# A change to a kernel

A Trainium2 kernel in Tile for eight cores. Each change is traced through the code before it is run; then its result is given, and at the end why.

## The inputs

From the reference program:

~~~python
D_MODEL = 2048
BATCH = 1
SEQ = 256
DEPTH = 2
PLE_DIM = 256
MIX_WIDTH = D_MODEL
DN_WIDTH = MIX_WIDTH // 2
HG_WIDTH = MIX_WIDTH - DN_WIDTH
DN_HEAD_DIM = 128
DN_HEADS = DN_WIDTH // DN_HEAD_DIM
HG_HEAD_DIM = 128
HG_HEADS = HG_WIDTH // HG_HEAD_DIM
CONV_WIDTH = 4
DN_CHUNK = 64
HG_CHUNK = 64
NORM_EPS = 1e-6
L2_EPS = 1e-6
SPLITS = (3 * DN_WIDTH, DN_WIDTH, DN_HEADS, DN_HEADS, HG_WIDTH, HG_WIDTH, HG_WIDTH, HG_WIDTH)
IN_WIDTH = sum(SPLITS)
kernel_name = "hybrid_gdn_hgrn2_parallel_heads"
_drawn_inputs = setup_float32
def setup_float32(seed: int = 0) -> dict:
    key = jax.random.key(0)
    ks = jax.random.split(key, 16)
    f32 = jnp.float32
    x = jax.random.normal(ks[0], (BATCH, SEQ, D_MODEL), f32)
    p = jax.random.normal(ks[1], (DEPTH, BATCH, SEQ, PLE_DIM), f32)
    norm_w = 1.0 + 0.02 * jax.random.normal(ks[2], (DEPTH, D_MODEL), f32)
    w_in = jax.random.normal(ks[3], (DEPTH, D_MODEL, IN_WIDTH), f32) * D_MODEL ** -0.5
    dn_conv_w = jax.random.normal(ks[4], (DEPTH, CONV_WIDTH, 3 * DN_WIDTH), f32) * CONV_WIDTH ** -0.5
    dn_A_log = jnp.log(jax.random.uniform(ks[5], (DEPTH, DN_HEADS), f32, 1.0, 16.0))
    dt = jnp.exp(jax.random.uniform(ks[6], (DEPTH, DN_HEADS), f32, np.log(1e-3), np.log(1e-1)))
    dn_dt_bias = dt + jnp.log(-jnp.expm1(-dt))
    dn_norm_w = 1.0 + 0.02 * jax.random.normal(ks[7], (DEPTH, DN_HEAD_DIM), f32)
    hg_lb_logits = 0.5 * jax.random.normal(ks[8], (DEPTH, HG_WIDTH), f32)
    hg_norm_w = 1.0 + 0.02 * jax.random.normal(ks[9], (DEPTH, HG_HEAD_DIM), f32)
    w_out = jax.random.normal(ks[10], (DEPTH, MIX_WIDTH, D_MODEL), f32) * MIX_WIDTH ** -0.5
    w_ple_up = jax.random.normal(ks[11], (DEPTH, PLE_DIM, D_MODEL), f32) * PLE_DIM ** -0.5
    w_ple_gate = jax.random.normal(ks[12], (DEPTH, D_MODEL, D_MODEL), f32) * D_MODEL ** -0.5
    final_norm_w = 1.0 + 0.02 * jax.random.normal(ks[13], (D_MODEL,), f32)
    return {"x": x, "p": p, "norm_w": norm_w, "w_in": w_in, "dn_conv_w": dn_conv_w,
            "dn_A_log": dn_A_log, "dn_dt_bias": dn_dt_bias, "dn_norm_w": dn_norm_w,
            "hg_lb_logits": hg_lb_logits, "hg_norm_w": hg_norm_w, "w_out": w_out,
            "w_ple_up": w_ple_up, "w_ple_gate": w_ple_gate, "final_norm_w": final_norm_w}
def setup_float32(seed=0):
    import zlib
    import numpy as np
    out = dict(_drawn_inputs(seed))
    spreads = {}
    factors = {'norm_w': 2.826,
     'dn_norm_w': 6.296,
     'hg_lb_logits': 3.452,
     'hg_norm_w': 6.043,
     'final_norm_w': 2.774}
    for name, (base, spread) in spreads.items():
        noise = np.random.default_rng([zlib.crc32(name.encode()), seed]).standard_normal(out[name].shape)
        drawn = base * np.exp(spread * noise) if base else spread * noise
        out[name] = __import__('jax').numpy.asarray(drawn.astype(out[name].dtype))
    for name, factor in factors.items():
        out[name] = (out[name] * factor).astype(out[name].dtype)
    return out
def setup_inputs():
    return {k: jnp.asarray(v).astype(jnp.bfloat16) for k, v in setup_float32(0).items()}
~~~

## The kernel

This version passes the check below. Parts that the changes do not touch are left out, as marked.

~~~python
from concourse import mybir
import concourse.bass as bass
import contextlib
F32 = mybir.dt.float32
BF = mybir.dt.bfloat16
I32 = mybir.dt.int32
ALU = mybir.AluOpType
ACT = mybir.ActivationFunctionType
ALL = ("core_a", "core_b", "hbm")
GROUPS = [list(range(8))]
EPS = 1e-6
SYNC = mybir.DependencyInfo(mybir.DependencyClass.Sync, mybir.DependencyReason.DATA)
def input_shard_spec():
# ... lines 14 to 20 left out
        "final_norm_w": (ALL,),
# ... lines 22 to 27 stand in the diff
class Thread:
    def __init__(self, gen, prio, t):
        self.gen, self.prio, self.t, self.req = gen, prio, t, None
class Sched:
# ... lines 32 to 35 left out
    def add(self, gen, prio=5, t=0.0):
        th = Thread(gen, prio, t)
        self.threads.append(th)
        self.step(th, None)
# ... lines 40 to 58 left out
    def run(self):
        while self.threads:
# ... lines 61 to 99 left out
            e0 = first.req[0]
            s, _, th = min((c for c in cand if c[2].req[0] == e0 and c[0] <= s0 + 0.2), key=lambda c: (c[1], c[0]))
            tok = None
            if len(th.req) > 2 and th.req[2] is not None:
# ... lines 104 to 110 stand in the diff
    ins = {k_: v_[tuple(slice(None) for _ in v_.shape)] for k_, v_ in ins.items()}
# ... lines 112 to 118 stand in the diff
def build(tc, nc, ins, out, es):
    V, S, G, T = nc.vector, nc.scalar, nc.gpsimd, nc.tensor
    cst = es.enter_context(tc.sbuf_pool(name="cst", bufs=1))
    wp = es.enter_context(tc.sbuf_pool(name="wp", bufs=1))
# ... lines 123 to 133 stand in the diff
    xs = sb.tile([128, 2, 2048], BF, name="xs", tag="b8a")
    x_ap = ins["x"][0].rearrange("(t p) d -> p t d", p=128)
    for t in range(2):
        nc.scalar.dma_start(out=xs[:, t, :], in_=x_ap[:, t, :])
# ... lines 138 to 146 left out
    def load_block(l, nm, half=None):
        ks = HALF[half]
        if nm in ("hf", "hi"):
# ... lines 150 to 157 left out
    def load_wide(which, l):
        src = ins["w_out" if which == "wo" else "w_ple_gate"]
# ... lines 160 to 163 left out
    def load_p(l):
        a = nc.sync.dma_start(out=pin[:, l, :, :], in_=ins["p"][l, 0].rearrange("(t p) d -> p t d", p=128))
        wu[l] = wp.tile([128, 2, 256], BF, name=f"wu{l}")
        b = nc.sync.dma_start(out=wu[l][:], in_=ins["w_ple_up"][l].rearrange("(k p) n -> p k n", p=128))
        return [a, b]
    def after(dmas, what):
        for d in dmas:
            tc.add_manual_dep(d.ins, what.ins.name, SYNC, reason="bulk load behind exchange")
# ... lines 172 to 185 left out
    for nm in ("q", "hf", "hi", "hq", "v", "hz", "z"):
        load_block(0, nm)
# ... lines 188 to 193 stand in the diff
        out=wba[1][:], in_=ins["w_in"][1, bass.ds(pid * 256, 256), 4096:4112].rearrange("(c p) n -> p c n", p=128)
    )
    fnw = sb.tile([128, 256], BF, name="fnw")
# ... lines 197 to 201 left out
    one_c, eps_c, eps128_c = cc_[:, 0:1], cc_[:, 1:2], cc_[:, 2:3]
    ones_bf = cst.tile([128, 128], BF, name="ones_bf")
# ... lines 204 to 211 stand in the diff
    G.iota(si[:], pattern=[[0, 128]], base=0, channel_multiplier=1)
    idf = cst.tile([128, 128], F32, name="idf")
    V.tensor_tensor(idf[:], ri[:], si[:], op=ALU.is_equal)
    lm = cst.tile([128, 8, 128], BF, name="lm")
    V.tensor_copy(lm[:, 7, :], idf[:])
    idb = lm[:, 7, :]
# ... lines 218 to 226 left out
    for nm in ("k", "q", "v"):
        xpads[nm] = wk.tile([128, 260], BF, name=f"xpad{nm}")
        V.memset(xpads[nm][:, 0:3], 0.0)
    ss0 = sb.tile([128, 2], F32, name="ss0")
    sqj = sb.tile([128, 2048], BF, name="sqj", tag="Am")
# ... lines 232 to 253 stand in the diff
        yield ("at", 2.2)
        tok = yield ("P", 0.1, "i")
        nps = pi.tile([128, 16], BF, name="nps", tag="i")
        T.transpose(nps[:], vec[0:16, :], lm[0:16, 7, 0:16])
# ... lines 258 to 291 stand in the diff
        else:
            yield ("V", 0.6)
            V.tensor_tensor(
                hT0[:, 4 * q : 4 * q + 4, t * 128 : (t + 1) * 128], tp[:],
                nw0[:, 4 * q : 4 * q + 4].unsqueeze(2).to_broadcast([128, 4, 128]), op=ALU.mult,
# ... lines 297 to 301 left out
    def t_vc():
        yield ("at", 8.8)
        tok = yield ("P", 0.1, "c")
        vps = pc.tile([128, 48], BF, name="vps", tag="c")
        T.transpose(vps[:], vec[:], lm[0:48, 7, 0:48])
        yield ("V", 0.12)
# ... lines 308 to 328 stand in the diff
        yield ("V", 0.14)
        V.tensor_tensor(caus[:], ge[:, 0, :], idb, op=ALU.add)
        yield ("f", ev_lm)
    def t_cm():
# ... lines 333 to 347 stand in the diff
        yield ("f", ev_cm)
    def t_sc():
        m16 = cst.tile([128, 128], I32, name="m16")
# ... lines 351 to 385 left out
        tok = yield ("P", 0.3, "c")
# ... lines 387 to 391 left out
    def t_res():
        yield ("at", 33.0)
        for c in range(2):
            tok = yield ("P", 0.2, "c")
            tp = pc.tile([128, 256], BF, name="tpx", tag="c")
# ... lines 397 to 403 left out
    def layer(l):
        w = W[l]
        E = {}
        def ev(n):
# ... lines 408 to 415 stand in the diff
            evx = X["evx"]
            hk = [evx[:, k % 2, k // 2, :] for k in range(16)]
            rbc = sb.tile([128, 256], F32, name="rbc1")
            rcol = sb.tile([128, 2], F32, name="rcol1")
# ... lines 420 to 428 left out
        A = ctxA.__enter__()
        trig = {}
        def send(cc, slot, dst, src, key, delay=2.9, repeat="R p f -> S p R f"):
            inc = cc.remote_dma_broadcast_einops(dst, src, remote_sem=cc.sems[slot], repeat=repeat)
            trig[key] = cc.last_trigger
            cc.wait_inc(cc.sems[slot], inc, acquire=[dst])
        def t_proj():
            blocks = ["k", "ba", "q", "fi", "hq", "v", "hz", "z"]
            first = []
            for nm in blocks:
                if nm == "ba" and l == 1:
                    continue
                if l == 0:
                    yield ("at", ARR0[nm])
                else:
                    yield ("w", X["arr"][nm])
# ... lines 445 to 455 stand in the diff
                        g, e = kgroups[1]
                        yield ("w", e)
# ... lines 458 to 474 stand in the diff
                            )
# ... lines 476 to 493 stand in the diff
        PR = {"k": 1, "ba": 1, "q": 3, "fi": 2, "hq": 2, "v": 3, "hz": 4, "z": 4}
        def consume(nm, ps, tok):
            if nm in ("k", "q", "v"):
                return t_conv(nm, ps, tok)
# ... lines 498 to 500 left out
        def sigm(src, nm, tok=None, out=None):
            e = wk.tile([128, 256], F32, name=f"e_{nm}")
            yield ("A", 0.3)
# ... lines 504 to 511 stand in the diff
            S.activation(out, e[:], ACT.Exp, scale=-1.0)
# ... lines 513 to 517 left out
        At = wk.tile([128, 384], BF, name="At")
        Pt = wk.tile([128, 384], BF, name="Pt")
        vt = wk.tile([128, 2, 128], BF, name="vt")
        Xf = [None, None]
# ... lines 522 to 529 stand in the diff
            cp = pc.tile([128, 256], F32, name="cp", tag="c")
# ... lines 531 to 534 left out
            sg = wk.tile([128, 256], BF, name=f"s_{nm}")
# ... lines 536 to 569 left out
            xn = kn if nm == "k" else qn
# ... lines 571 to 573 left out
            if nm == "q":
# ... lines 575 to 579 left out
                yield ("w", ev("Dc"))
# ... lines 581 to 590 stand in the diff
                nr = 16
# ... lines 592 to 600 stand in the diff
                yield ("A", 0.31)
                S.activation(rbc[:], rbc[:], ACT.Exp, scale=-0.5)
# ... lines 603 to 618 stand in the diff
                yield ("V", 0.2)
                V.scalar_tensor_tensor(
                    jk2[:], rbc[:, t * 128 : (t + 1) * 128], 1.0, idf[:], op0=ALU.mult, op1=ALU.mult,
# ... lines 622 to 631 stand in the diff
            S.activation(ab[:], bas[:, 1, :], ACT.Abs, bias=dt_c)
            yield ("A", 0.31)
            S.activation(ab[:], ab[:], ACT.Exp, scale=-1.0)
            yield ("A", 0.4)
            S.activation(ab[:], ab[:], ACT.Ln, bias=one_c)
# ... lines 637 to 642 stand in the diff
            yield ("V", 0.6)
            V.tensor_tensor_scan(Sc[:], cc_[:, 0:1].to_broadcast([128, 256]), ab[:], 0.0, op0=ALU.mult, op1=ALU.add)
            scol = wk.tile([128, 2], F32, name="scol")
            for t in range(2):
                jk = wk.tile([128, 128], F32, name="jk")
                yield ("V", 0.2)
                V.scalar_tensor_tensor(
                    jk[:], Sc[:, t * 128 : (t + 1) * 128], 1.0, idf[:], op0=ALU.mult, op1=ALU.mult,
                    accum_out=scol[:, t : t + 1],
                )
            De = wk.tile([128, 384], F32, name="De")
            yield ("V", 0.26)
            V.tensor_scalar(De[:, 0:256], Sc[:], scol[:, 0:1], 0.0, op0=ALU.subtract, op1=ALU.max)
            yield ("V", 0.2)
            V.tensor_scalar(De[:, 256:384], Sc[:, 128:256], scol[:, 1:2], 0.0, op0=ALU.subtract, op1=ALU.max)
            yield ("A", 0.5)
            S.activation(Dc[:], De[:], ACT.Exp, scale=nexpA[:, l : l + 1])
            yield ("w", ev_lm)
            yield ("V", 0.14)
            V.tensor_tensor(Dc[:, 0:128], Dc[:, 0:128], caus[:], op=ALU.mult)
            yield ("V", 0.14)
            V.tensor_tensor(Dc[:, 256:384], Dc[:, 256:384], caus[:], op=ALU.mult)
            yield ("f", ev("Dc"))
        def t_at():
            yield ("w", ev("kn"), ev("beta"))
            kb = wk.tile([128, 256], BF, name="kb")
# ... lines 669 to 676 left out
            V.tensor_tensor(At[:], kkp[:], Dc[:], op=ALU.mult)
# ... lines 678 to 689 stand in the diff
            T.matmul(tps[:], BT[:, 0, :], idb, start=True, stop=True)
            XY = w2.tile([128, 2, 128], BF, name=f"XY{t}")
            yield ("V", 0.2)
            V.tensor_tensor(XY[:, 0, :], idb, tps[:], op=ALU.subtract)
            yield ("f", tok)
# ... lines 695 to 700 stand in the diff
                Tm = wk.tile([128, 128], BF, name=f"Tm{t}")
                yield ("A", 0.16)
                S.activation(Tm[:], tps[:], ACT.Copy)
# ... lines 704 to 720 left out
        ef = wk.tile([128, 2, 128], F32, name="ef")
        hv = wk.tile([128, 2, 128], BF, name="hv")
        nrc = wk.tile([128, 2], F32, name="nrc")
        hkk = wk.tile([128, 2, 128], BF, name="hkk")
        hq = wk.tile([128, 2, 128], BF, name="hq")
        EK = sb.tile([128, 2, 2, 8, 128], BF, name="EK", tag="b8a")
        EE, Kx = EK[:, 0], EK[:, 1]
        Qx = sb.tile([128, 2, 8, 128], BF, name="Qx", tag="Qx")
# ... lines 729 to 747 stand in the diff
            yield ("f", ev("nrc"))
        def t_hf():
            yield ("V", 0.2)
            V.tensor_scalar(ef[:], ef[:], 1e18, None, op0=ALU.min)
            l1 = wk.tile([128, 2, 128], F32, name="l1")
# ... lines 753 to 760 left out
            if l == 1:
                yield ("V", 0.34)
                V.tensor_tensor(ef[:], ef[:], lbb[:].unsqueeze(1).to_broadcast([128, 2, 128]), op=ALU.mult)
                l2 = wk.tile([128, 2, 128], F32, name="l2", tag="sgf")
# ... lines 765 to 775 stand in the diff
                    yield ("go", t_ep(t, half), 2)
            tok = yield ("P", 0.13, "c")
            ktp = pc.tile([128, 2, 128], BF, name="ktp", tag="c")
# ... lines 779 to 783 left out
            else:
                S.activation(hkk[:], ktp[:], ACT.Copy, scale=lbp[:, 0:1])
            yield ("f", tok, ev("hkk"))
# ... lines 787 to 796 stand in the diff
            left[f"E{t}"] -= 1
            if left[f"E{t}"] == 0:
                yield ("f", ev(f"E{t}"))
# ... lines 800 to 802 left out
                V.tensor_tensor(
                    Kx[:, t], EE[:, t], hkk[:, t, :].unsqueeze(1).to_broadcast([128, 8, 128]), op=ALU.mult
# ... lines 805 to 819 stand in the diff
            yield ("V", 0.6)
            V.tensor_tensor(
                Qx[:, t], EE[:, t], hq[:, t, :].unsqueeze(1).to_broadcast([128, 8, 128]), op=ALU.mult
# ... lines 823 to 849 left out
        def t_oh():
# ... lines 851 to 856 left out
            for i in range(8):
                T.matmul(oh[:, 128:256], hv[:, 1, :], Am[:, 1, i, :], start=i == 0, stop=False)
            T.matmul(oh[:, 128:256], hv[:, 0, :], Ax[:], start=False, stop=True)
            yield from t_tail(oh, tok, "h", pg, "g")
# ... lines 861 to 876 stand in the diff
            yield ("A", 0.31)
            S.activation(sq[:], o[:], ACT.Square)
# ... lines 879 to 896 left out
            if which == "h":
                send(A, 0, evyb[:], y[:], "yb")
                yield ("fd", ev("yb"), 2.6)
                if l == 0:
                    after([load_block(1, "k", 0), load_block(1, "k", 1)], trig["yb"])
# ... lines 902 to 909 stand in the diff
# ... lines 910 to 935 left out
# ... lines 936 to 943 stand in the diff
                for t in range(2):
                    T.transpose(tp[:, t * 128 : (t + 1) * 128], pin[:, l, t, kk * 128 : (kk + 1) * 128], idb)
# ... lines 946 to 948 left out
            for c in range(2):
                cs = slice(c * 128, (c + 1) * 128)
                tok = yield ("P", 0.25, "c")
                ups_ = pc.tile([128, 256], F32, name="upp", tag="c")
                for kk in range(2):
                    if l == 0:
                        T.matmul(ups_[:], wu[l][:, kk, cs], pT[:, l, kk, :], start=kk == 0, stop=kk == 1)
# ... lines 956 to 962 stand in the diff
        def t_out():
            held = []
# ... lines 965 to 976 stand in the diff
                cs = slice(c * 128, (c + 1) * 128)
# ... lines 978 to 984 stand in the diff
            hb = wk.tile([128, 256], BF, name=f"hb{c}")
            if l == 0:
                yield ("w", ev_h0)
# ... lines 988 to 997 left out
            V.tensor_tensor(h1[:, c, :], ps[:], h[:, c, :], op=ALU.add)
            yield ("f", tok, ev(f"hh{c}"))
        B = {}
# ... lines 1001 to 1007 stand in the diff
                B["z"] = [sb.tile([128, 8, 258], BF, name=f"evz{t}") for t in range(2)]
# ... lines 1009 to 1025 stand in the diff
                        T.matmul(ps[:], evh[0][:, R, cs], wg[l][:, 2 * R, :], start=R == 0, stop=False)
            yield ("w", ev("h1"))
            for c in range(2):
                cs = slice(c * 128, (c + 1) * 128)
# ... lines 1030 to 1036 stand in the diff
                        T.matmul(ps[:], evh[1][:, R, cs], wg[l][:, 2 * R + 1, :], start=False, stop=R == 7)
                yield ("go", (t_x if l == 0 else t_fin)(c, ps, tok), 0)
# ... lines 1039 to 1044 left out
            hws = [wk.tile([128, 256], BF, name=f"hw{c}") for c in range(2)]
# ... lines 1046 to 1051 stand in the diff
            S.activation(upw[:, c, :], uph[:, c, :], ACT.Copy, scale=nw_c)
# ... lines 1053 to 1059 stand in the diff
            V.tensor_tensor(m_[:], th[:], upw[:, c, :], op=ALU.mult)
            yield ("V", 0.34)
            V.tensor_tensor(hws[c][:], m_[:], huw[:, c, :], op=ALU.add)
# ... lines 1063 to 1071 left out
        def t_b():
            yield ("w", ev("sq0"), ev("sq1"))
            tok = yield ("P", 0.5, "c")
            bss = pc.tile([16, 512], F32, name="bss", tag="c")
            for c in range(2):
# ... lines 1077 to 1083 stand in the diff
            send(B["cc"], 2, X["evb"][:], bsl[:], "b", repeat="R p f -> S (R p) f")
# ... lines 1085 to 1094 left out
        if l == 1:
            hu = sb.tile([128, 2, 256], F32, name="hut")
            of = sb.tile([128, 2, 8, 256], BF, name="of", tag="b8b")
        def t_hu():
            yield ("w", ev("hh0"), ev("hh1"))
            for t in range(2):
                tok = yield ("P", 0.3, "c")
# ... lines 1102 to 1114 stand in the diff
            V.tensor_tensor(m_[:], th[:], uph[:, t, :], op=ALU.mult)
            yield ("V", 0.34)
            V.tensor_tensor(m_[:], m_[:], hu[:, t, :], op=ALU.add)
# ... lines 1118 to 1143 left out
        def t_fin_a(t, evz, sst):
# ... lines 1145 to 1148 left out
                out=out[0, t * 128 : (t + 1) * 128, :], in_=of[:, t].rearrange("p r n -> p (r n)")
# ... lines 1150 to 1156 stand in the diff
            sch.add(t_vc(), 1)
            sch.add(t_sc(), 4)
            sch.add(t_lm(), 4)
            sch.add(t_cm(), 6)
            sch.add(t_res(), 8)
        t0 = 0.0
# ... lines 1163 to 1171 left out
        for t in range(2):
            for half in range(2):
                sch.add(t_am(t, half), 2, t0)
        sch.add(t_ax(), 2, t0)
# ... lines 1176 to 1181 stand in the diff
                sch.add(t_pre(c), 3, t0)
            sch.add(t_b(), 1, t0)
# ... lines 1184 to 1191 left out
~~~

## The check

Each version is built for the chip and then run in the instruction-level simulator with its race detector on. The run must end, and the outputs must be finite and agree with the reference within bounds. A version can fail by a data race, a semaphore race, a deadlock, NaN or inf, wrong values, a read of memory that it has not written, or a refusal by the build. The simulator fills memory that was never written with NaN and refuses most reads of bytes that still belong to an earlier tile. Tile gives a tile its slot at its first write; tiles of one tag take their slots in the order in which the code first writes them, while other ready work may be reordered; a deadlock over slots is found when the kernel is built.

## Change 1, to the kernel above

~~~diff
--- before.py
+++ after.py
@@ -22,6 +22,7 @@
     }
 OFF = {"q": 0, "k": 1024, "v": 2048, "z": 3072, "hq": 4112, "hf": 5136, "hi": 6160, "hz": 7184}
 LAT = 0.15
+ET = mybir.EngineType
 class Ev:
     def __init__(self, t=None):
         self.t = t
@@ -104,7 +105,7 @@
                 tok = Ev()
                 self.rings[th.req[2]][1].append(tok)
             self.clk[e0] = s + th.req[1]
-            th.t = s + th.req[1] + LAT
+            th.t = s + th.req[1] + (th.req[3] if len(th.req) > 3 else LAT)
             self.step(th, tok)
 def kernel(tc, ins, outs):
     nc = tc.nc
@@ -112,7 +113,7 @@
     with contextlib.ExitStack() as es:
         es.enter_context(
             tc.manual_schedule(
-                engines={mybir.EngineType.PE, mybir.EngineType.Activation, mybir.EngineType.DVE}
+                engines={ET.PE, ET.Activation, ET.DVE, ET.Pool}
             )
         )
         build(tc, nc, ins, outs[0], es)
@@ -123,11 +124,11 @@
     sb = es.enter_context(tc.sbuf_pool(name="sb", bufs=1))
     wk = es.enter_context(tc.sbuf_pool(name="wk", bufs=1))
     w2 = es.enter_context(tc.sbuf_pool(name="w2", bufs=2))
-    pm = es.enter_context(tc.psum_pool(name="pm", bufs=2))
+    pm = es.enter_context(tc.psum_pool(name="pm", bufs=4))
     pc = es.enter_context(tc.psum_pool(name="pc", bufs=2))
     pi = es.enter_context(tc.psum_pool(name="pi", bufs=2))
     pg = es.enter_context(tc.psum_pool(name="pg", bufs=2))
-    sch = Sched({"mm": 2, "c": 2, "i": 2, "g": 2})
+    sch = Sched({"mm": 4, "c": 2, "i": 2, "g": 2})
     S.preload_act_table_set("natural_log_exp_and_others")
     vec = sb.tile([48, 128], BF, name="vec")
     nc.sync.dma_start(out=vec[0:16, :], in_=ins["norm_w"][0].rearrange("(k p) -> k p", p=128))
@@ -188,6 +189,7 @@
     xo = sb.tile([128, 2, 256], BF, name="xo")
     nc.sync.dma_start(out=xo[:], in_=x_ap[:, :, bass.ds(pid * 256, 256)])
     load_wide("wo", 0)
+    load_p(0)
     load_wide("wg", 0)
     wba[1] = wp.tile([128, 2, 16], BF, name="wba1")
     nc.sync.dma_start(
@@ -204,8 +206,8 @@
     V.memset(ones_bf[:], 1.0)
     ones_f = cst.tile([128, 128], F32, name="ones_f")
     V.memset(ones_f[:], 1.0)
-    o16_f = cst.tile([128, 128], F32, name="o16_f")
-    V.memset(o16_f[:], 1.0 / 16)
+    o16_b = cst.tile([128, 128], BF, name="o16_b")
+    V.memset(o16_b[:], 1.0 / 16)
     ri = cst.tile([128, 128], I32, name="ri")
     G.iota(ri[:], pattern=[[1, 128]], base=0, channel_multiplier=0)
     si = cst.tile([128, 128], I32, name="si")
@@ -232,22 +234,23 @@
     hT0 = sb.tile([128, 16, 256], BF, name="hT0", tag="b8b")
     nw0 = cst.tile([128, 16], F32, name="nw0")
     rcol0 = sb.tile([128, 2], F32, name="rcol0")
-    dg0 = sb.tile([128, 2, 128], F32, name="dg0")
-    rbc0 = sb.tile([128, 256], F32, name="rbc0")
+    ssh = sb.tile([128, 2, 2], F32, name="ssh")
+    xn_ = sb.tile([128, 2, 2048], BF, name="xn_", tag="xn")
+    ev_xn = [Ev(), Ev()]
     ge = sb.tile([128, 8, 128], BF, name="ge", tag="Qx")
     caus = cst.tile([128, 128], BF, name="caus")
     vc = cst.tile([128, 48], F32, name="vc")
     diag = cst.tile([128, 24, 128], BF, name="diag")
     sc = cst.tile([128, 2, 2], F32, name="sc")
     nexpA = cst.tile([128, 2], F32, name="nexpA")
-    sel = cst.tile([128, 2, 128], F32, name="sel")
+    sel = cst.tile([128, 2, 128], BF, name="sel")
     cm = cst.tile([128, 9, 128], BF, name="cm")
     lbp = cst.tile([128, 2], F32, name="lbp")
     lbb = cst.tile([128, 128], F32, name="lbb")
     h_in = sb.tile([128, 2, 256], F32, name="h_0")
     pT = sb.tile([128, 2, 2, 256], BF, name="pT")
     vpid = nc.vector.partition_id()
-    ev_rbc0, ev_diag, ev_lm, ev_cm, ev_sc, ev_h0 = Ev(), [Ev(), Ev()], Ev(), Ev(), Ev(), Ev()
+    ev_diag, ev_lm, ev_cm, ev_sc, ev_h0 = [Ev(), Ev()], Ev(), Ev(), Ev(), Ev()
     ev_hT = [Ev() for _ in range(4)]
     hT_left = [[2] for _ in range(4)]
     def t_nw():
@@ -258,34 +261,41 @@
         yield ("V", 0.1)
         V.tensor_copy(nw0[:], nps[:])
         yield ("f", tok)
-    def t_sq():
-        for t in range(2):
-            yield ("at", 4.05 if t == 0 else 5.7)
-            yield ("A", 1.9)
-            S.activation(sqj[:], xs[:, t, :], ACT.Square, accum_out=ss0[:, t : t + 1])
+    def t_sq(t):
+        t0 = 4.05 if t == 0 else 5.7
+        yield ("go", t_sqv(t, t0), 0)
+        yield ("at", t0)
+        yield ("A", 1.05)
+        S.activation(sqj[:, 0:1024], xs[:, t, 0:1024], ACT.Square, accum_out=ssh[:, t, 0:1])
+        yield ("w", ev_ss[t])
+        yield ("V", 0.07)
+        V.tensor_tensor(ss0[:, t : t + 1], ssh[:, t, 0:1], ssh[:, t, 1:2], op=ALU.add)
         yield ("A", 0.19)
-        S.activation(rcol0[:], ss0[:], ACT.Ln, scale=1.0 / 2048, bias=eps_c)
+        S.activation(rcol0[:, t : t + 1], ss0[:, t : t + 1], ACT.Ln, scale=1.0 / 2048, bias=eps_c)
         yield ("A", 0.1)
-        S.activation(rcol0[:], rcol0[:], ACT.Exp, scale=-0.5)
-        for t in range(2):
-            yield ("V", 0.2)
-            V.tensor_scalar(dg0[:, t, :], idf[:], rcol0[:, t : t + 1], None, op0=ALU.mult)
-        tok = yield ("P", 0.9, "c")
-        rps = pc.tile([128, 256], F32, name="rps", tag="c")
-        T.matmul(rps[:], ones_f[:], dg0[:].rearrange("p t n -> p (t n)"), start=True, stop=True)
-        yield ("V", 0.34)
-        V.tensor_copy(rbc0[:], rps[:])
-        yield ("f", tok, ev_rbc0)
+        S.activation(rcol0[:, t : t + 1], rcol0[:, t : t + 1], ACT.Exp, scale=-0.5)
+        yield ("V", 0.6)
+        V.tensor_scalar(xn_[:, t, :], xs[:, t, :], rcol0[:, t : t + 1], None, op0=ALU.mult)
+        yield ("f", ev_xn[t])
+    ev_ss = [Ev(), Ev()]
+    def t_sqv(t, t0):
+        yield ("at", t0)
+        yield ("V", 1.1)
+        V.scalar_tensor_tensor(
+            sqj[:, 1024:2048], xs[:, t, 1024:2048], 1.0, xs[:, t, 1024:2048], op0=ALU.mult, op1=ALU.mult,
+            accum_out=ssh[:, t, 1:2],
+        )
+        yield ("f", ev_ss[t])
     def t_xpose(t, q):
-        yield ("at", 4.1 if t == 0 else 5.75)
+        yield ("w", ev_xn[t])
         pool, tag = ((pi, "i"), (pg, "g"))[q % 2]
         tok = yield ("P", 0.43, tag)
         tp = pool.tile([128, 4, 128], BF, name="tpx", tag=tag)
         for j in range(4):
-            T.transpose(tp[:, j, :], xs[:, t, (4 * q + j) * 128 : (4 * q + j + 1) * 128], idb)
-        if t == 1 and q == 3:
+            T.transpose(tp[:, j, :], xn_[:, t, (4 * q + j) * 128 : (4 * q + j + 1) * 128], idb)
+        if q % 2 == 1:
             for j in range(4):
-                yield ("A", 0.25)
+                yield ("A", 0.25, None, 0.0)
                 S.activation(
                     hT0[:, 4 * q + j, 128:256], tp[:, j, :], ACT.Copy, scale=nw0[:, 4 * q + j : 4 * q + j + 1]
                 )
@@ -308,21 +318,25 @@
         V.tensor_copy(vc[:], vps[:])
         yield ("f", tok)
         for i in (1, 4, 7, 10):
-            yield ("V", 0.17)
+            yield ("V", 0.17, None, 0.0)
             V.tensor_scalar(diag[:, i, :], idb, vc[:, 16 + i : 17 + i], None, op0=ALU.mult)
         yield ("f", ev_diag[0])
-        for i in range(12, 24):
-            G.tensor_scalar(diag[:, i, :], idf[:], vc[:, 16 + i : 17 + i], None, op0=ALU.mult)
+        yield ("go", t_diag3(), 12)
         yield ("go", t_diag2(), 4)
         yield ("go", t_lb(), 9)
     def t_diag2():
         for i in (0, 3, 6, 9, 2, 5, 8, 11):
-            yield ("A", 0.29)
+            yield ("A", 0.29, None, 0.0)
             S.activation(diag[:, i, :], idb, ACT.Copy, scale=vc[:, 16 + i : 17 + i])
         yield ("f", ev_diag[1])
+    def t_diag3():
+        yield ("at", 30.0)
+        for i in range(12, 24):
+            yield ("G", 0.6, None, 0.0)
+            G.tensor_scalar(diag[:, i, :], idf[:], vc[:, 16 + i : 17 + i], None, op0=ALU.mult)
     def t_lm():
         for i in range(8):
-            yield ("V", 0.14)
+            yield ("V", 0.14, None, 0.0)
             V.tensor_scalar(ge[:, i, :], xf[:], float(2**i), None, op0=ALU.is_ge)
         yield ("V", 0.53)
         V.tensor_tensor(lm[:, 0:7, :], ge[:, 0:7, :], ge[:, 1:8, :], op=ALU.subtract)
@@ -333,15 +347,15 @@
         bi = cst.tile([128, 128], I32, name="bi")
         ne = cst.tile([128, 128], F32, name="ne")
         for i in range(7):
-            yield ("V", 0.14)
+            yield ("V", 0.14, None, 0.0)
             V.tensor_scalar(bi[:], ri[:], i, 1, op0=ALU.logical_shift_right, op1=ALU.bitwise_and)
-            yield ("V", 0.2)
+            yield ("V", 0.2, None, 0.0)
             V.tensor_tensor(ne[:], up_[:], bi[:], op=ALU.not_equal)
-            yield ("V", 0.2)
+            yield ("V", 0.2, None, 0.0)
             V.scalar_tensor_tensor(
                 cm[:, i if i < 4 else i + 1, :], xr[:], float(2**i), ne[:], op0=ALU.is_lt, op1=ALU.mult
             )
-        yield ("V", 0.14)
+        yield ("V", 0.14, None, 0.0)
         V.tensor_copy(cm[:, 4, :], up_[:])
         yield ("V", 0.14)
         V.tensor_scalar(cm[:, 8, :], up_[:], -1.0, 1.0, op0=ALU.mult, op1=ALU.add)
@@ -408,8 +422,8 @@
             return E.setdefault(n, Ev())
         if l == 0:
             hk = [hT0[:, k, :] for k in range(16)]
-            rbc, rcol = rbc0, rcol0
-            E["rbc"], E["rcol"] = ev_rbc0, ev_rbc0
+            rbc = rcol = None
+            E["rbc"] = E["rcol"] = Ev(0.0)
             h = h_in
             kgroups = [(list(range(4 * q, 4 * q + 4)), ev_hT[q]) for q in range(4)]
         else:
@@ -445,11 +459,11 @@
                 if l == 1 and nm in ("k", "q"):
                     g, e = kgroups[0]
                     yield ("w", e)
-                    tok = yield ("P", 0.25, "mm")
+                    tok = yield ("P", 0.25, "mm", 0.0)
                     ps = pm.tile([128, 256], F32, name="pp", tag="mm")
                     for i, k in enumerate(g):
                         if i and i % 2 == 0:
-                            yield ("P", 0.25)
+                            yield ("P", 0.25, None, 0.0)
                         T.matmul(ps[:], w[nm][:, k, :], hk[k], start=i == 0, stop=False)
                     first.append((nm, ps, tok))
                     if nm == "q":
@@ -458,17 +472,17 @@
                         for nm_, ps, tok in first:
                             for i, k in enumerate(g):
                                 if i % 2 == 0:
-                                    yield ("P", 0.25)
+                                    yield ("P", 0.25, None, 0.0 if i < 6 else LAT)
                                 T.matmul(ps[:], w[nm_][:, k, :], hk[k], start=False, stop=i == 7)
                             yield ("go", consume(nm_, ps, tok), PR[nm_])
                     continue
                 if nm == "fi":
                     for t in range(2):
-                        tok = yield ("P", 0.25, "mm")
+                        tok = yield ("P", 0.25, "mm", 0.0)
                         ps = pm.tile([128, 2, 128], F32, name="pp", tag="mm")
                         for i, k in enumerate(korder):
                             if i and i % 2 == 0:
-                                yield ("P", 0.25)
+                                yield ("P", 0.25, None, 0.0 if i < 14 else LAT)
                             T.matmul(
                                 ps[:], hk[k][:, t * 128 : (t + 1) * 128], w["fi"][:, k, :, :],
                                 start=i == 0, stop=i == 15,
@@ -476,18 +490,18 @@
                         yield ("go", t_fi(t, ps, tok), PR["fi"])
                     continue
                 if nm == "ba":
-                    tok = yield ("P", 0.22, "c")
+                    tok = yield ("P", 0.22, "c", 0.0)
                     ps = pc.tile([16, 256], F32, name="bp", tag="c")
                 else:
                     if l == 0 and nm == "k":
                         yield ("w", ev_hT[0])
-                    tok = yield ("P", 0.22, "mm")
+                    tok = yield ("P", 0.22, "mm", 0.0)
                     ps = pm.tile([128, 256], F32, name="pp", tag="mm")
                 for i, k in enumerate(korder):
                     if l == 0 and nm == "k" and i % 4 == 0:
                         yield ("w", ev_hT[i // 4])
                     if i and i % 2 == 0:
-                        yield ("P", 0.22)
+                        yield ("P", 0.22, None, 0.0 if i < 14 else LAT)
                     lhs = wba[0][:, k, :] if nm == "ba" else w[nm][:, k, :]
                     T.matmul(ps[:], lhs, hk[k], start=i == 0, stop=i == 15)
                 yield ("go", t_ba(ps, tok) if nm == "ba" else consume(nm, ps, tok), PR[nm])
@@ -504,8 +518,12 @@
             S.activation(e[:], src, ACT.Exp, scale=-1.0)
             if tok is not None:
                 yield ("f", tok)
-            yield ("V", 0.2)
-            V.tensor_scalar(e[:], e[:], 1e18, None, op0=ALU.min)
+            if nm in ("q", "v", "hz", "z"):
+                yield ("G", 0.6)
+                G.tensor_scalar(e[:], e[:], 1e18, None, op0=ALU.min)
+            else:
+                yield ("V", 0.2)
+                V.tensor_scalar(e[:], e[:], 1e18, None, op0=ALU.min)
             yield ("A", 0.4)
             S.activation(e[:], e[:], ACT.Ln, bias=one_c)
             yield ("A", 0.31)
@@ -522,8 +540,12 @@
         def t_conv(nm, ps, tok):
             xpad = xpads[nm]
             yield ("w", ev("rbc"))
-            yield ("V", 0.34)
-            V.tensor_tensor(xpad[:, 3:259], ps[:], rbc[:], op=ALU.mult)
+            if l == 0:
+                yield ("A", 0.3)
+                S.activation(xpad[:, 3:259], ps[:], ACT.Copy)
+            else:
+                yield ("V", 0.34)
+                V.tensor_tensor(xpad[:, 3:259], ps[:], rbc[:], op=ALU.mult)
             yield ("f", tok)
             yield ("w", ev_diag[0] if nm == "k" else ev_diag[1])
             tok = yield ("P", 0.5, "c")
@@ -581,10 +603,11 @@
                 yield ("V", 0.47)
                 V.tensor_tensor(Pt[:], qkp[:], Dc[:], op=ALU.mult)
                 yield ("f", tok, ev("Pt"))
-        bas = wk.tile([128, 2, 256], F32, name="bas")
+        bas = wk.tile([128, 2, 256], F32, name="bas") if l == 1 else None
+        batok, barel = [], [2]
         def t_ba(ps, tok):
             if l == 0:
-                src = sb.tile([16, 256], F32, name="ba0")
+                src = sb.tile([16, 256], BF, name="ba0")
                 yield ("V", 0.34)
                 V.tensor_copy(src[:], ps[:])
                 yield ("f", tok)
@@ -592,9 +615,9 @@
             else:
                 src = X["evb"]
                 nr = 128
-                tok = yield ("P", 0.5, "c")
+                tok = yield ("P", 0.14, "c")
                 rps = pc.tile([128, 256], F32, name="rps", tag="c")
-                T.matmul(rps[:], o16_f[:], src[:, 256:512], start=True, stop=True)
+                T.matmul(rps[:], o16_b[:], src[:, 256:512], start=True, stop=True)
                 yield ("A", 0.36)
                 S.activation(rbc[:], rps[:], ACT.Ln, scale=1.0 / 2048, bias=eps_c)
                 yield ("f", tok)
@@ -603,16 +626,21 @@
                 yield ("f", ev("rbc"))
                 yield ("go", t_rcol(), 2)
             yield ("w", ev_sc)
-            tok = yield ("P", 1.0, "c")
+            tok = yield ("P", 0.27, "c")
+            batok.append(tok)
             bap = pc.tile([128, 2, 256], F32, name="bap", tag="c")
             for g in range(2):
                 T.matmul(bap[:, g, :], sel[0:nr, g, :], src[:, 0:256], start=True, stop=True)
+            if l == 0:
+                yield ("go", t_beta(bap), 2)
+                yield from t_decay(bap)
+                return
             yield ("w", ev("rbc"))
             yield ("V", 0.6)
             V.tensor_tensor(bas[:], bap[:], rbc[:].unsqueeze(1).to_broadcast([128, 2, 256]), op=ALU.mult)
             yield ("f", tok)
-            yield ("go", t_beta(), 2)
-            yield from t_decay()
+            yield ("go", t_beta(bas), 2)
+            yield from t_decay(bas)
         def t_rcol():
             for t in range(2):
                 jk2 = wk.tile([128, 128], F32, name="jk2")
@@ -622,10 +650,15 @@
                     accum_out=rcol[:, t : t + 1],
                 )
             yield ("f", ev("rcol"))
-        def t_beta():
+        def ba_done():
+            barel[0] -= 1
+            return barel[0] == 0 and l == 0
+        def t_beta(bas):
             yield from sigm(bas[:, 0, :], "b", None, beta[:])
+            if ba_done():
+                yield ("f", batok[0])
             yield ("f", ev("beta"))
-        def t_decay():
+        def t_decay(bas):
             dt_c = sc[:, 1, l : l + 1]
             ab = wk.tile([128, 256], F32, name="ab")
             yield ("A", 0.4)
@@ -637,6 +670,8 @@
             rl = wk.tile([128, 256], F32, name="rl")
             yield ("V", 0.27)
             V.tensor_scalar(rl[:], bas[:, 1, :], dt_c, 0.0, op0=ALU.add, op1=ALU.max)
+            if ba_done():
+                yield ("f", batok[0])
             yield ("V", 0.34)
             V.tensor_tensor(ab[:], ab[:], rl[:], op=ALU.add)
             Sc = wk.tile([128, 256], F32, name="Sc")
@@ -678,12 +713,20 @@
             yield ("f", tok)
             for t in range(2):
                 yield ("go", t_inv(t), 0)
+        def t_bt(t, BT):
+            yield ("G", 1.3)
+            G.tensor_tensor(
+                BT[:, 3:7, :], At[:, t * 256 : t * 256 + 128].unsqueeze(1).to_broadcast([128, 4, 128]),
+                lm[:, 3:7, :], op=ALU.mult,
+            )
+            yield ("f", ev(f"BT{t}"))
         def t_inv(t):
             BT = wk.tile([128, 7, 128], BF, name=f"BT{t}")
-            yield ("V", 0.54)
+            yield ("go", t_bt(t, BT), 0)
+            yield ("V", 0.3)
             V.tensor_tensor(
-                BT[:], At[:, t * 256 : t * 256 + 128].unsqueeze(1).to_broadcast([128, 7, 128]),
-                lm[:, 0:7, :], op=ALU.mult,
+                BT[:, 0:3, :], At[:, t * 256 : t * 256 + 128].unsqueeze(1).to_broadcast([128, 3, 128]),
+                lm[:, 0:3, :], op=ALU.mult,
             )
             tok = yield ("P", 0.07, "i")
             tps = pi.tile([128, 128], F32, name="tps", tag="i")
@@ -695,6 +738,8 @@
             yield ("V", 0.14)
             V.tensor_tensor(XY[:, 1, :], idb, BT[:, 0, :], op=ALU.subtract)
             for i in range(1, 7):
+                if i == 3:
+                    yield ("w", ev(f"BT{t}"))
                 tok = yield ("P", 0.07, "i")
                 tps = pi.tile([128, 128], F32, name="tps", tag="i")
                 T.matmul(tps[:], BT[:, i, :], XY[:, 0, :], start=True, stop=True)
@@ -729,19 +774,21 @@
         Am = sb.tile([128, 2, 8, 128], BF, name="Am", tag="Am")
         Ax = wk.tile([128, 128], BF, name="Ax")
         nh = wk.tile([128, 2, 128], BF, name="nh")
-        nl = wk.tile([128, 2, 128], BF, name="nl")
         left = {"fi": 2, "E0": 2, "E1": 2, "am": 5}
         def t_fi(t, ps, tok):
             yield ("w", ev("nrc"))
+            yield ("A", 0.25, None, 0.0)
+            S.activation(ef[:, t, :], ps[:, 0, :], ACT.Exp, scale=nrc[:, t : t + 1] if l else -1.0)
             yield ("A", 0.25)
-            S.activation(ef[:, t, :], ps[:, 0, :], ACT.Exp, scale=nrc[:, t : t + 1])
-            yield ("A", 0.25)
-            S.activation(hv[:, t, :], ps[:, 1, :], ACT.Copy, scale=rcol[:, t : t + 1])
+            S.activation(hv[:, t, :], ps[:, 1, :], ACT.Copy, scale=rcol[:, t : t + 1] if l else 1.0)
             yield ("f", tok)
             left["fi"] -= 1
             if left["fi"] == 0:
                 yield from t_hf()
         def t_nrc():
+            if l == 0:
+                yield ("f", ev("nrc"))
+                return
             yield ("w", ev("rcol"))
             yield ("V", 0.07)
             V.tensor_scalar(nrc[:], rcol[:], -1.0, None, op0=ALU.mult)
@@ -765,11 +812,10 @@
                 yield ("A", 0.4)
                 S.activation(l2[:], ef[:], ACT.Ln, bias=one_c)
                 yield ("V", 0.34)
-                V.tensor_tensor(l1[:], l1[:], l2[:], op=ALU.subtract)
-            yield ("V", 0.2)
-            V.tensor_copy(nh[:], l1[:])
-            yield ("V", 0.34)
-            V.tensor_tensor(nl[:], l1[:], nh[:], op=ALU.subtract)
+                V.tensor_tensor(nh[:], l1[:], l2[:], op=ALU.subtract)
+            else:
+                yield ("V", 0.2)
+                V.tensor_copy(nh[:], l1[:])
             yield ("f", ev("nl"))
             for t in range(2):
                 for half in range(2):
@@ -787,10 +833,9 @@
         def t_ep(t, half):
             yield ("w", ev_cm)
             c0 = 4 * half + (1 if half and t else 0)
-            tok = yield ("P", 0.53, "g")
+            tok = yield ("P", 0.27, "g")
             ep = pg.tile([128, 4, 128], F32, name="ep", tag="g")
-            T.matmul(ep[:], nh[:, t, :], cm[:, c0 : c0 + 4, :], start=True, stop=False)
-            T.matmul(ep[:], nl[:, t, :], cm[:, c0 : c0 + 4, :], start=False, stop=True)
+            T.matmul(ep[:], nh[:, t, :], cm[:, c0 : c0 + 4, :], start=True, stop=True)
             yield ("A", 0.48)
             S.activation(EE[:, t, half * 4 : half * 4 + 4, :], ep[:], ACT.Exp, scale=-1.0)
             yield ("f", tok)
@@ -805,15 +850,19 @@
                 )
                 yield ("f", ev(f"K{t}"))
         def t_hq(ps, tok):
-            hqs = wk.tile([128, 256], F32, name="hqs")
-            yield ("w", ev("rbc"))
-            yield ("V", 0.34)
-            V.tensor_tensor(hqs[:], ps[:], rbc[:], op=ALU.mult)
-            yield ("f", tok)
+            hqs = ps
+            if l == 1:
+                hqs = wk.tile([128, 256], F32, name="hqs")
+                yield ("w", ev("rbc"))
+                yield ("V", 0.34)
+                V.tensor_tensor(hqs[:], ps[:], rbc[:], op=ALU.mult)
+                yield ("f", tok)
             sg = wk.tile([128, 256], BF, name="s_hq")
             yield from sigm(hqs[:], "hq", None, sg[:])
             yield ("V", 0.34)
             V.tensor_tensor(hq[:].rearrange("p t n -> p (t n)"), hqs[:], sg[:], op=ALU.mult)
+            if l == 0:
+                yield ("f", tok)
             yield ("f", ev("hq"))
         def t_qx(t):
             yield ("w", ev("hq"))
@@ -861,16 +910,21 @@
         zg = {}
         def t_z(nm, ps, tok):
             zs = wk.tile([128, 256], F32, name=f"zs{nm}")
-            yield ("w", ev("rbc"))
-            yield ("V", 0.34)
-            V.tensor_tensor(zs[:], ps[:], rbc[:], op=ALU.mult)
-            yield ("f", tok)
+            zi = ps
+            if l == 1:
+                zi = zs
+                yield ("w", ev("rbc"))
+                yield ("V", 0.34)
+                V.tensor_tensor(zs[:], ps[:], rbc[:], op=ALU.mult)
+                yield ("f", tok)
             sg = wk.tile([128, 256], BF, name=f"s_{nm}")
-            yield from sigm(zs[:], nm, None, sg[:])
+            yield from sigm(zi[:], nm, None, sg[:])
             wcol = (44 if nm == "hz" else 42) + l
             yield ("V", 0.34)
-            V.scalar_tensor_tensor(zs[:], zs[:], vc[:, wcol : wcol + 1], sg[:], op0=ALU.mult, op1=ALU.mult)
+            V.scalar_tensor_tensor(zs[:], zi[:], vc[:, wcol : wcol + 1], sg[:], op0=ALU.mult, op1=ALU.mult)
             zg[nm] = zs
+            if l == 0:
+                yield ("f", tok)
             yield ("f", ev("z" + nm))
         def t_tail(o, tok, which, pool, tag):
             sq = wk.tile([128, 256], BF, name=f"osq{which}")
@@ -902,8 +956,6 @@
             else:
                 send(A, 1, evya[:], y[:], "ya")
                 yield ("fd", ev("ya"), 2.6)
-                if l == 0:
-                    after(load_p(0), trig["ya"])
         def t_u():
             yield ("w", ev("X0"), ev("vt"))
             U = wk.tile([128, 2, 128], BF, name="U")
@@ -936,8 +988,9 @@
             yield from t_tail(od, tok, "d", pi, "i")
         uph = wk.tile([128, 2, 256], F32, name="uph")
         def t_up():
-            yield ("w", ev("ya"))
-            yield ("at", 0)
+            yield ("at", 36.0 if l == 0 else 0.0)
+            if l == 1:
+                yield ("w", ev("X0"))
             for kk in range(2):
                 tok = yield ("P", 0.2, "c")
                 tp = pc.tile([128, 256], BF, name="tpx", tag="c")
@@ -956,7 +1009,7 @@
                     else:
                         T.matmul(ups_[:], pT[:, l, kk, cs], wu[l][:, kk, :], start=kk == 0, stop=kk == 1)
                 yield ("A", 0.3)
-                S.activation(uph[:, c, :], ups_[:], ACT.Copy)
+                S.activation(uph[:, c, :], ups_[:], ACT.Copy, scale=0.5)
                 yield ("f", tok)
             yield ("f", ev("up"))
         h1 = sb.tile([128, 2, 256], F32, name=f"h1_{l}", tag="h1")
@@ -965,12 +1018,12 @@
             yield ("w", ev("yb"))
             for c in range(2):
                 cs = slice(c * 128, (c + 1) * 128)
-                tok = yield ("P", 0.25, "mm")
+                tok = yield ("P", 0.25, "mm", 0.0)
                 ps = pm.tile([128, 256], F32, name="pp", tag="mm")
                 held.append((ps, tok))
                 for R in range(8):
                     if R and R % 2 == 0:
-                        yield ("P", 0.25)
+                        yield ("P", 0.25, None, 0.0 if R < 6 else LAT)
                     T.matmul(ps[:], wo[l][:, 8 + R, cs], evyb[:, R, :], start=R == 0, stop=False)
             yield ("w", ev("ya"))
             for c in range(2):
@@ -978,7 +1031,7 @@
                 ps, tok = held[c]
                 for R in range(8):
                     if R % 2 == 0:
-                        yield ("P", 0.25)
+                        yield ("P", 0.25, None, 0.0 if R < 6 else LAT)
                     T.matmul(ps[:], wo[l][:, R, cs], evya[:, R, :], start=False, stop=R == 7)
                 yield ("go", t_h(c, ps, tok), 0)
         def t_h(c, ps, tok):
@@ -1001,7 +1054,7 @@
         def open_b():
             if l == 0:
                 evx = sb.tile([128, 2, 8, 256], BF, name="evx", tag="b8b")
-                evb = sb.tile([128, 512], F32, name="evb")
+                evb = sb.tile([128, 512], BF, name="evb")
                 X["evx"], X["evb"] = evx, evb
                 shared = [evx[:], evb[:]]
             else:
@@ -1009,17 +1062,25 @@
                 shared = [B["z"][0][:], B["z"][1][:]]
             B["ctx"] = tc.collective(replica_groups=GROUPS, shared_outs=shared, sems=3 if l == 0 else 2)
             B["cc"] = B["ctx"].__enter__()
+        def t_tab():
+            yield ("w", ev("ya"))
+            yield ("A", 1.3)
+            S.preload_act_table_set("exp_and_others")
+        def t_tab2():
+            yield ("w", ev("th0"), ev("th1"))
+            yield ("A", 1.3)
+            S.preload_act_table_set("natural_log_exp_and_others")
         def t_gate():
             held = []
             yield ("w", ev("h0"))
             for c in range(2):
                 cs = slice(c * 128, (c + 1) * 128)
-                tok = yield ("P", 0.25, "mm")
+                tok = yield ("P", 0.25, "mm", 0.0)
                 ps = pm.tile([128, 256], F32, name="pp", tag="mm")
                 held.append((ps, tok))
                 for R in range(8):
                     if R and R % 2 == 0:
-                        yield ("P", 0.25)
+                        yield ("P", 0.25, None, 0.0 if R < 6 else LAT)
                     if l == 0:
                         T.matmul(ps[:], wg[l][:, 2 * R, cs], evh[0][:, R, :], start=R == 0, stop=False)
                     else:
@@ -1030,7 +1091,7 @@
                 ps, tok = held[c]
                 for R in range(8):
                     if R % 2 == 0:
-                        yield ("P", 0.25)
+                        yield ("P", 0.25, None, 0.0 if R < 6 else LAT)
                     if l == 0:
                         T.matmul(ps[:], wg[l][:, 2 * R + 1, cs], evh[1][:, R, :], start=False, stop=R == 7)
                     else:
@@ -1046,6 +1107,8 @@
         def t_pre(c):
             nw_c = vc[:, 40 + c : 41 + c]
             yield ("w", ev(f"hh{c}"), ev("up"))
+            yield ("V", 0.34)
+            V.tensor_tensor(h1[:, c, :], h1[:, c, :], uph[:, c, :], op=ALU.add)
             yield ("A", 0.36)
             S.activation(huw[:, c, :], h1[:, c, :], ACT.Copy, scale=nw_c)
             yield ("A", 0.36)
@@ -1053,7 +1116,9 @@
             yield ("f", ev(f"pre{c}"))
         def t_x(c, ps, tok):
             th = wk.tile([128, 256], F32, name=f"th{c}")
-            yield from sigm(ps[:], f"g{c}", tok, th[:])
+            yield ("A", 0.3)
+            S.activation(th[:], ps[:], ACT.Tanh, scale=0.5)
+            yield ("f", tok, ev(f"th{c}"))
             yield ("w", ev(f"pre{c}"))
             m_ = wk.tile([128, 256], F32, name=f"m{c}")
             yield ("V", 0.34)
@@ -1077,7 +1142,7 @@
                 T.matmul(bss[:, 0:256], wba[1][:, c, :], hws[c][:], start=c == 0, stop=c == 1)
             for c in range(2):
                 T.matmul(bss[:, 256:512], ones_bf[:, 0:16], sqn[:, c, :], start=c == 0, stop=c == 1)
-            bsl = sb.tile([16, 512], F32, name="bsl")
+            bsl = sb.tile([16, 512], BF, name="bsl")
             yield ("V", 0.6)
             V.tensor_copy(bsl[:], bss[:])
             yield ("f", tok)
@@ -1102,13 +1167,16 @@
                 tp = pc.tile([128, 256], F32, name="tpf", tag="c")
                 for c in range(2):
                     T.transpose(tp[:, c * 128 : (c + 1) * 128], h1[:, c, t * 128 : (t + 1) * 128], idf[:])
-                yield ("A", 0.3)
-                S.activation(hu[:, t, :], tp[:], ACT.Copy)
+                yield ("w", ev("up"))
+                yield ("V", 0.34)
+                V.tensor_tensor(hu[:, t, :], tp[:], uph[:, t, :], op=ALU.add)
                 yield ("f", tok)
             yield ("f", ev("hu"))
         def t_fin(t, ps, tok):
             th = wk.tile([128, 256], F32, name=f"th{t}")
-            yield from sigm(ps[:], f"g{t}", tok, th[:])
+            yield ("A", 0.3)
+            S.activation(th[:], ps[:], ACT.Tanh, scale=0.5)
+            yield ("f", tok, ev(f"th{t}"))
             yield ("w", ev("hu"), ev("up"))
             m_ = wk.tile([128, 256], F32, name=f"m{t}")
             yield ("V", 0.34)
@@ -1150,7 +1218,8 @@
             )
         if l == 0:
             sch.add(t_nw(), 0)
-            sch.add(t_sq(), 0)
+            for t in range(2):
+                sch.add(t_sq(t), 0)
             for t in range(2):
                 for q in range(4):
                     sch.add(t_xpose(t, q), 1)
@@ -1176,6 +1245,8 @@
         sch.add(t_oh(), 1, t0)
         sch.add(t_up(), 7, t0)
         sch.add(t_out(), 4, t0)
+        sch.add(t_tab(), 0, t0)
+        sch.add(t_tab2(), 0, t0)
         sch.add(t_gate(), 4, t0)
         if l == 0:
             for c in range(2):
~~~

### Trace

1. The hunks in order.
- `ET` alias. `th.t` takes a fourth request field. `manual_schedule` gains `ET.Pool`.
- `pm` goes from `bufs=2` to `bufs=4`, and `Sched` from `"mm": 2` to `"mm": 4`. `pc`, `pi`, `pg` keep 2.
- `load_p(0)` moves up front. `o16_f` becomes bf16 `o16_b`. `dg0`, `rbc0` go; `ssh` and `xn_` (tag `xn`) come. `sel` becomes bf16.
- `t_sq(t)` splits the squares between ScalarE and VectorE and writes `xn_`; `t_xpose` transposes `xn_`.
- `t_diag3`: 12 GpSimd writes of `diag[:, 12:24]`. Zero latencies in many yields.
- Layer 0 drops `rbc`/`rcol`. `t_proj`, `t_out`, `t_gate` keep their matmuls.
- `sigm` clamps on GpSimd for q, v, hz, z. `t_conv`, `t_hq`, `t_z` and `t_beta`/`t_decay` read PSUM directly at l=0.
- `t_bt` builds `BT[:, 3:7]` on GpSimd. `nl` is dropped from `t_ep`.
- `uph` is halved; the gate uses `Tanh` with `t_tab`/`t_tab2`; `evb`, `bsl` become bf16; `h1`/`hu` absorb `uph`.

2. Input norm. `t_sq` writes `ssh[:, t, 0:1]` on ScalarE and `t_sqv` writes `ssh[:, t, 1:2]` on VectorE, into disjoint halves of `sqj` (0:1024 and 1024:2048). The add waits on `ev_ss[t]` and follows the ScalarE square. `ev_ss` is assigned after `def t_sq` but before `sch.add(t_sq(t), 0)` runs the body, so the closure finds it. `xn_[:, t, :]` is written whole before `("f", ev_xn[t])`, and `t_xpose` waits on that. Every byte read has a writer.

3. Layer 0 without `rbc`. Scaling rows of x before the projection replaces scaling columns afterwards, so `t_conv` copies `ps`, `t_hq` uses `hqs = ps`, `t_fi` uses `-1.0` and `1.0`. `E["rbc"]` is `Ev(0.0)`, so the waits on it need no firing. `t_nrc` fires `nrc` at once. In `bas = ... if l == 1 else None`, the l=0 path passes `bap` to `t_beta(bap)` and `t_decay(bap)`, so `None` is never indexed. `barel` goes from 2 to 1 to 0, and the last reader frees `batok[0]`.

4. Does any GpSimd operand lie in PSUM? `sigm`'s clamp works on `e`, a `wk` tile; `t_bt` reads `At` and `lm` and writes `BT`, all SBUF; `t_diag3` reads `idf` and `vc`. None does. VectorE with two PSUM inputs? `t_hq` multiplies `hqs` (PSUM) by `sg` (SBUF); `t_z` takes `zi` from PSUM, a column of `vc` and `sg`; `hu` takes `tp` from PSUM and `uph` from SBUF. One PSUM tensor each; legal.

5. `BT`. `t_inv` at i=1 and 2 uses `BT[:, 1:3]`, written on VectorE. `if i == 3: yield ("w", ev(f"BT{t}"))` precedes the first read of slices 3 to 6. Range 0:3 plus 3:7 covers all seven slices.

6. The gate. With sigmoid(x) = 0.5 + 0.5·tanh(x/2), up·sigmoid equals `uph` + `uph`·th when `uph` holds up/2. `t_up` scales by 0.5, `t_pre` adds `uph` to `h1`, and `hws` adds `th*upw` to `huw`, which is computed from the updated `h1`. At l=1, `hu` takes `uph` and `t_fin` adds `th*uph`. The identity holds. `t_up` is no longer behind `ya`; `load_p(0)` now runs at the start and no longer needs `trig["ya"]`.

7. Matmul dtypes. `sel` and `src` (`ba0`, then `evb`) are both bf16; `o16_b` and `evb` are bf16, and 1/16 is exact there. `evb` and `bsl` change together, so the exchange keeps matching element types. Dropping `nl` leaves the log gates in bf16, about 8 significant bits; whether that exceeds the tolerance cannot be settled from the bounds given, so it stays a possible value fault.

8. PSUM space: do the four pools still fit? Tiles per tag:
- `mm`: `pp` `[128, 256]` F32 = 1024 bytes a partition.
- `c`: `bap` `[128, 2, 256]` F32 = 2048 bytes.
- `i`: `kkp` `[128, 384]` F32 = 1536 bytes.
- `g`: `ep` `[128, 4, 128]` F32 = 2048 bytes.

Packed by bytes, these tiles come to 4·1024 + 2·2048 + 2·1536 + 2·2048 = 15360 bytes, under 16384. Padded to a bank, as a PSUM slot is, the count is 4 + 2 + 2 + 2 = 10 banks. The Trainium skill's PSUM page gives 8 banks of 2 KiB per partition. The earlier code needed 2 + 2 + 2 + 2 = 8, exactly all of them.

9. Is the padding real here, or could two 1 KiB `pp` tiles share a bank? The code offers a test. `t_out` opens c=0 with `start=R == 0, stop=False` for R=0..7, then opens c=1 in the second `mm` slot with `start=True`, and later returns to c=0 with `start=False`. By the skill's PSUM page, a matmul that starts a group clears the written bits of the whole 2 KiB bank over the quadrants it writes. Were both slots in one bank, the start of c=1 would clear c=0's bits, and the next c=0 matmul (R=0 of `evya`) would overwrite the partial sum of eight matmuls. The simulator follows those bits, and the earlier version passes with this order unchanged. The same holds for `k` and `q` of layer 1 in `t_proj`: `first` holds both groups open. So the two slots of `pm` lie in different banks although each tile is half a bank. Packing by bytes is excluded.

10. Could any pool be out of use at the time? All four are entered on `es` by `es.enter_context(tc.psum_pool(...))` at the top of `build`, and `es` closes after it. `pc`, `pi`, `pg` each have users: `vps`, `nps`, `ep`. No pool closes before another opens. The request is 10 · 2048 = 20480 bytes against 16384, 4096 over.

11. Remaining places. `t_tab` waits on `ya` and `t_tab2` on `th0`, `th1`, which `t_x` or `t_fin` fire; no cycle. `xn_` adds 8 KiB of SBUF, but the total cannot be formed from the printed lines.

12. Weighing. The dropped `nl` is only a possible value fault, met at run time. The two extra `pm` slots come first and depend on no schedule: with slots a bank apart, as step 9 derives, ten banks are asked of eight, and allocation should be refused at build. The remaining doubt is whether the allocator places slots in some way that step 9 does not cover. The forecast is a build refusal for lack of PSUM space.

Verdict before the run: the build refuses it (chance of passing: 21 in 100).

### Result

The version was refused by the build.

~~~text
ValueError: Not enough space for pool "pg" with 4 kb per partition, max_allocated=0 in MemoryType.PSUM. There was 0 banks left
Pool allocated at kernel.py:153
~~~

## Trying a fix

Steps 8 to 10 found this fault. The message's "0 banks left" for pool "pg" is `pm` 4, `pc` 2 and `pi` 2 filling eight banks; its "4 kb" is the two banks of `pg`. `pm` and the scheduler's `"mm"` count must both return to 2.

~~~diff
--- before.py
+++ after.py
@@ -125,9 +125,9 @@
     wk = es.enter_context(tc.sbuf_pool(name="wk", bufs=1))
     w2 = es.enter_context(tc.sbuf_pool(name="w2", bufs=2))
-    pm = es.enter_context(tc.psum_pool(name="pm", bufs=4))
+    pm = es.enter_context(tc.psum_pool(name="pm", bufs=2))
     pc = es.enter_context(tc.psum_pool(name="pc", bufs=2))
     pi = es.enter_context(tc.psum_pool(name="pi", bufs=2))
     pg = es.enter_context(tc.psum_pool(name="pg", bufs=2))
-    sch = Sched({"mm": 4, "c": 2, "i": 2, "g": 2})
+    sch = Sched({"mm": 2, "c": 2, "i": 2, "g": 2})
     S.preload_act_table_set("natural_log_exp_and_others")
     vec = sb.tile([48, 128], BF, name="vec")
~~~

The pools then ask for 2 + 2 + 2 + 2 = 8 banks of 8, as before the change. The new risk is a slot wait, since `t_hq` and `t_z` now hold `mm` longer at layer 0; they wait there for no later matmul of `t_proj`, and `t_out` and `t_gate` hold at most two. Hidden until now may be an SBUF overrun from `xn_`, a value error from dropping `nl`, or a fault of the ordered Pool queue. None is shown, so a pass is likelier. Chance of passing: 76 in 100.

The patched version read memory that it had not written, or went out of bounds.

~~~text
concourse.bass_interp.WorkerFailure: Worker process crashed during simulation: 1 (exit code 1), 2 (exit code 1), 3 (exit code 1), 4 (exit code 1), 5 (exit code 1), 6 (exit code 1), 7 (exit code 1), 8 (exit code 1)
Worker 1 raised RuntimeError: Attempt to read data for sbuf tensor hT0_203 (id: 41) accessed memory that's partially uninitialized
(The other workers' errors are in this exception's `raised`, and on stderr.)
~~~

### A second try, on top of the first

The first fault is gone: the version builds and runs, and a second fault that it hid now shows. The message names `hT0`, partially uninitialized. In `t_xpose` the ScalarE branch writes `hT0[:, 4 * q + j, 128:256]`, fixed columns that were right while its condition was `t == 1 and q == 3`. The change made the condition `q % 2 == 1`, so t=0 with q=1 or 3 also writes 128:256 and t=1 overwrites it. Columns 0:128 of k = 4 to 7 and 12 to 15 get no writer, since the `else` branch serves only even q. `t_proj` reads `hT0[:, k, :]` whole. A repair must place each t in its own columns, as the `else` branch does; this keeps the split between the engines. No other printed write has this slip.

~~~diff
--- before.py
+++ after.py
@@ -298,5 +298,6 @@
                 yield ("A", 0.25, None, 0.0)
                 S.activation(
-                    hT0[:, 4 * q + j, 128:256], tp[:, j, :], ACT.Copy, scale=nw0[:, 4 * q + j : 4 * q + j + 1]
+                    hT0[:, 4 * q + j, t * 128 : (t + 1) * 128], tp[:, j, :], ACT.Copy,
+                    scale=nw0[:, 4 * q + j : 4 * q + j + 1],
                 )
         else:
~~~

With t of 0 and 1, q of 0 to 3 and j of 0 to 3, every k gets columns 0:128 and 128:256 exactly once, so the projections read only written bytes. No tile, slot or event is added. The build and its slot check already passed. What the early stop may still hide is later: the bf16 log gates without `nl`, the bf16 `evb`, and the order of the Pool work around the exchanges. A pass stays likelier. Chance of passing: 80 in 100.

The patched version passed the check.

The run confirms both repairs together in the simulator; it is not a run on a chip. The patch cures both faults for the check and gives up the four `mm` slots. The first try's "must both return to 2" is too strong: the bank count limits only the sum over the four pools to eight. The `hT0` edit gives up nothing.

## Why change 1 failed

A PSUM slot is padded to a whole bank, and the pools open together may ask for no more than the 8 banks of 2 KiB per partition that the Trainium skill's PSUM page gives. Before the change the four pools asked for two slots each, which used every bank and left none for a larger `bufs`.

The second fault breaks another rule: every byte that a plain matmul reads, as the projections read `hT0`, must have been written, so each index that reaches the branch must write its own columns. The old condition, `t == 1 and q == 3`, let in only the t whose columns are 128:256.

On a chip. The build refuses this version, so no program exists and nothing reaches a chip.

The trace in hindsight. Step 8 decided the refusal, with step 9 excluding half-bank packing. The result settles step 12's doubt about slot placement: slots are counted in whole banks.

Step 2 is false in "Every byte read has a writer". It followed `xn_` into `t_xpose` but did not test the constant slice of `hT0` against the widened condition. The refusal masked that second fault, and the run after the first try showed it. Step 7's doubt about dropping `nl` is settled for this check by the passing run, since the patched version keeps `nl` dropped.

To carry over. When a change raises `bufs` of a PSUM pool, count slots as whole 2 KiB banks over all pools open together, against eight, however small the tiles are. When it widens a branch condition, check that constant slices inside, such as `128:256`, still fit every index that now enters.
